# A change to a kernel

A Trainium2 kernel in raw Bass. Each change is traced through the code before it is run; then its result is given, and at the end why.

## The inputs

From the reference program:

~~~python
D_MODEL = 1024
BATCH = 1
SEQ = 1024
DEPTH = 1
DEC_BATCH = 8
DEC_SEQ = 8
PAST_LEN = 4096
PAGE_SIZE = 128
N_HEADS = 8
KV_HEADS = 2
HPG = N_HEADS // KV_HEADS
HEAD_DIM = 64
ATT_W = N_HEADS * HEAD_DIM
KV_W = KV_HEADS * HEAD_DIM
N_BRANCH = 3
L_CMP = 32
L_SEL = 64
CMP_PER_SEL = L_SEL // L_CMP
N_SEL = 16
N_FORCED = 3
N_TOP = N_SEL - N_FORCED
WINDOW = 512
Q_BLK = 128
SCALE = HEAD_DIM ** -0.5
ROT_DIM = HEAD_DIM // 4
ROPE_THETA = 500000.0
POOL_WINDOWS = (2, 4, 8, 16)
POOL_GROUPS = len(POOL_WINDOWS)
POOL_W = D_MODEL - ATT_W
POOL_GC = POOL_W // POOL_GROUPS
POOL_HIST = max(POOL_WINDOWS) - 1
MIX_W = ATT_W + POOL_W
OFF_KVC = ATT_W
OFF_KVS = OFF_KVC + 2 * KV_W
OFF_KVW = OFF_KVS + 2 * KV_W
OFF_GATE = OFF_KVW + 2 * KV_W
OFF_POOL = OFF_GATE + N_HEADS * N_BRANCH
IN_W = OFF_POOL + POOL_W
D_FF = -(-8 * D_MODEL // (3 * 256)) * 256
EPS = 1e-6
NEG = -1e30
kernel_name = 'nsa_pool_parallel_hybrid_step'
_drawn_inputs = setup_inputs
def setup_inputs(seed: int = 0) -> dict:
    key = jax.random.key(seed)
    ks = jax.random.split(key, 24)
    n_pages = PAST_LEN // PAGE_SIZE
    n_pool = (5 * DEC_BATCH * n_pages + 3) // 4
    win_buf = min(WINDOW, PAST_LEN)
    nrm = jax.random.normal
    f32 = jnp.float32
    page_table = jax.random.permutation(ks[7], n_pool)[:DEC_BATCH * n_pages]
    page_table = page_table.reshape(DEC_BATCH, n_pages).astype(jnp.int32)
    return {
        'x_prompt': nrm(ks[0], (BATCH, SEQ, D_MODEL), f32),
        'x_sample': nrm(ks[1], (DEC_BATCH, DEC_SEQ, D_MODEL), f32),
        'cache_kv_cmp': nrm(ks[2], (DEPTH, n_pool, PAGE_SIZE, 2, KV_HEADS, HEAD_DIM), f32),
        'cache_kv_sel': nrm(ks[3], (DEPTH, n_pool, PAGE_SIZE, 2, KV_HEADS, HEAD_DIM), f32),
        'cache_kv_win': nrm(ks[4], (DEPTH, DEC_BATCH, win_buf, 2, KV_HEADS, HEAD_DIM), f32),
        'state_pool': nrm(ks[5], (DEPTH, DEC_BATCH, POOL_HIST, POOL_W), f32),
        'page_table': page_table,
        'g_pre_mix': 1.0 + 0.1 * nrm(ks[8], (DEPTH, D_MODEL), f32),
        'g_post_mix': 1.0 + 0.1 * nrm(ks[9], (DEPTH, D_MODEL), f32),
        'g_pre_ffn': 1.0 + 0.1 * nrm(ks[10], (DEPTH, D_MODEL), f32),
        'g_post_ffn': 1.0 + 0.1 * nrm(ks[11], (DEPTH, D_MODEL), f32),
        'w_in': nrm(ks[12], (DEPTH, D_MODEL, IN_W), f32) * D_MODEL ** -0.5,
        'cmp_pos': (1.0 + 0.1 * nrm(ks[13], (DEPTH, L_CMP, 2, HEAD_DIM), f32)) / L_CMP,
        'w_cmp': nrm(ks[14], (DEPTH, 2, HEAD_DIM, HEAD_DIM), f32) * HEAD_DIM ** -0.5,
        'w_pool': nrm(ks[15], (DEPTH, POOL_GROUPS, POOL_GC, POOL_GC), f32) * POOL_GC ** -0.5,
        'pool_scale': 1.0 + 0.1 * nrm(ks[16], (DEPTH, POOL_W), f32),
        'w_out': nrm(ks[17], (DEPTH, MIX_W, D_MODEL), f32) * MIX_W ** -0.5,
        'w_gate': nrm(ks[18], (DEPTH, D_MODEL, D_FF), f32) * D_MODEL ** -0.5,
        'w_up': nrm(ks[19], (DEPTH, D_MODEL, D_FF), f32) * D_MODEL ** -0.5,
        'w_down': nrm(ks[20], (DEPTH, D_FF, D_MODEL), f32) * D_FF ** -0.5,
    }
def setup_inputs(seed=0):
    import zlib
    import numpy as np
    out = dict(_drawn_inputs(seed))
    spreads = {}
    factors = {'cmp_pos': 7.414}
    for name, (base, spread) in spreads.items():
        noise = np.random.default_rng([zlib.crc32(name.encode()), seed]).standard_normal(out[name].shape)
        drawn = base * np.exp(spread * noise) if base else spread * noise
        out[name] = __import__('jax').numpy.asarray(drawn.astype(out[name].dtype))
    for name, factor in factors.items():
        out[name] = (out[name] * factor).astype(out[name].dtype)
    return out
~~~

## The kernel

This version passes the check below. Parts that the changes do not touch are left out, as marked.

~~~python
from contextlib import ExitStack
import concourse.bass as bass
from concourse import mybir
F32 = mybir.dt.float32
I32 = mybir.dt.int32
U32 = mybir.dt.uint32
ALU = mybir.AluOpType
ACT = mybir.ActivationFunctionType
AX = mybir.AxisListType.X
P = 128
D = 1024
KD = D // P
SEQ = 1024
NT = SEQ // P
SB, ST = 8, 8
NS = SB * ST
TOK = SEQ + NS
TILES = NT + 1
# ... lines 19 to 22 left out
H, G, HPG, HD = 8, 2, 4, 64
ATT = H * HD
KV = G * HD
KVR = 2 * KV
LC, LS = 32, 64
WIN = 512
PW = 512
HIST = 15
NC_P = SEQ // LC
NC_S = PAST // LC
NBLK = PAST // LS
NGATE = H * 3
INW = ATT + 3 * KVR + NGATE + PW
ZKV = 3 * KVR + NGATE
# ... lines 37 to 41 left out
ROT = 16
PCOL = HIST + SEQ + SB * (HIST + ST)
CL = 4
NCH = LC // CL
# ... lines 46 to 55 left out
def constants():
# ... lines 57 to 91 left out
    kb, kt = r // 8, r % 8
# ... lines 93 to 97 left out
class Chain:
    def __init__(self, eng, sem):
        self.eng, self.sem, self.base, self.n = eng, sem, 0, 0
# ... lines 101 to 104 left out
    def loop(self, count, per):
        start = self.base + self.n
        return start, start + count * per
    def at(self, base):
        self.base, self.n = base, 0
def program(nc, a, out):
    ctx = ExitStack()
    with ctx:
        sem_names = {}
        def sem(name):
            if name not in sem_names:
                sem_names[name] = ctx.enter_context(nc.semaphore(name))
            return sem_names[name]
        arena = ctx.enter_context(nc.sbuf_tensor("arena", [P, 52400], F32))
        psum = ctx.enter_context(nc.psum_tensor("psum", [P, 8, 512], F32))
        u_dram = nc.dram_tensor("u_dram", (TILES * P, PW), F32, kind="Internal").ap()
        class Region:
            def __init__(self, start):
                self.at = start
# ... lines 124 to 140 left out
        z_all = keep(TILES, ZKV)
        qT = keep(TILES, HPG, P)
        ksT = keep(TILES * P)
        kwT = keep(TILES * P)
# ... lines 145 to 163 left out
        mixT = r2(KD, TOK)
# ... lines 165 to 167 left out
        ckT_p = r2(NC_P)
        cv_p = r2(KV)
# ... lines 170 to 178 left out
        work_at = r2.at
        rs = Region(work_at - LC * KVR)
# ... lines 181 to 185 left out
        sumT = rs(2 * SB, P)
        ck_s = rs(2 * SB, HD)
        ck_p = rs(G, HD)
        rope_a = rs(2 * SB, ROT)
        rope_b = rs(2 * SB, ROT)
        cmp_m = rs(SB)
# ... lines 192 to 207 stand in the diff
        raw_sel[1] = rq(LC, KVR)
        s_all = rq(PAST + 2 * NS + WIN)
        kT_cur = [rq(4 * P) for _ in range(2)]
# ... lines 211 to 228 left out
        def const(name):
            o, w = CONST[name]
            return cst[:, o:o + w] if o < NEARLY else late[:, o - NEARLY:o - NEARLY + w]
        ident = const("ident")
# ... lines 233 to 254 left out
        def bank(b):
            return psum[:, b, :]
# ... lines 257 to 262 stand in the diff
            eng.wait_ge(uT_saved, TILES + 1)
            eng.wait_ge(kT_saved, TILES + 1)
            eng.wait_ge(z_saved, TILES + 1)
            for s in range(2):
                eng.wait_ge(cmp_loaded[s], 16 * (SB * NCH // 2 + 1))
# ... lines 268 to 279 left out
        def setup_pe(pe):
# ... lines 281 to 322 left out
            pe.wait_ge(setup_dve_done, 9)
            for h in range(2):
# ... lines 325 to 330 stand in the diff
            act.wait_ge(setup_pe_done, 1)
            step_hist = uT[:, :, HIST + SEQ:PCOL].rearrange("p k (b c) -> p k b c", b=SB)[:, :, :, 0:HIST]
# ... lines 333 to 336 left out
            nc.scalar.activation(sumT[:, 0:SB, :], psum[:, 2:4, :].rearrange("p a (b n) -> p (a b) n", n=P), ACT.Copy).then_inc(setup_act_done, 1)
            act.wait_ge(setup_pe_done, 5)
            nc.scalar.activation(cv_s, psum[:, 4:6, :].rearrange("p a (b n) -> p (a b) n", n=P), ACT.Copy).then_inc(setup_act_done, 1)
            act.wait_ge(setup_pe_done, 6)
# ... lines 341 to 346 stand in the diff
            dve.wait_ge(setup_loaded, SETUP_LOADS)
            for c in range(2):
# ... lines 349 to 353 left out
            gates = z_all[:, :, ZKV - NGATE:ZKV]
# ... lines 355 to 384 left out
            scores = psum[0:NS, 0:2, :].rearrange("p a (b n) -> p (a b) n", n=P)
            step(nc.vector.tensor_reduce(cmp_m[0:NS, :], scores, AX, ALU.max))
            nc.vector.tensor_tensor(p_cmp[0:NS], scores, cmp_m[0:NS, :].unsqueeze(2).broadcast_to([NS, SB, P]),
                                    ALU.subtract).then_inc(setup_dve_done, 1)
            dve.wait_ge(p_exp, 1)
            step(nc.vector.tensor_reduce(cmp_l[0:NS, :], p_cmp[0:NS], AX, ALU.add))
            step(nc.vector.tensor_scalar(cmp_l[0:NS, :], cmp_l[0:NS, :], 1e-30, None, ALU.max))
# ... lines 392 to 397 stand in the diff
            step(nc.vector.tensor_reduce(cand[0][0:NS, :, 0:NCAND],
                                         psum[0:NS, 2:4, :].rearrange("p a (b n c) -> p (a b) n c", n=NBLK, c=2)[:, :, 1:NBLK - 1, :],
# ... lines 400 to 412 left out
            step(ins)
            step(nc.vector.memset(sel_mask, 0.0))
# ... lines 415 to 421 stand in the diff
                nc.gpsimd.tensor_copy(v_new[0:NS, c, :], z_all[0:NS, NT, c0 + KV:c0 + 2 * KV])
            nc.gpsimd.tensor_copy(kT_new[:, 0, :], ksT[:, SEQ:TOK])
            nc.gpsimd.tensor_copy(kT_new[:, 1, :], kwT[:, SEQ:TOK]).then_inc(new_saved, 1)
# ... lines 425 to 427 left out
            for k in range(4):
# ... lines 429 to 436 left out
                step(nc.gpsimd.tensor_tensor(uT[:, k, HIST:PCOL], src[:, HIST:PCOL], uT[:, k, HIST:PCOL], ALU.subtract))
            nc.gpsimd.memset(pool_a[0][:, 0:1], 0.0).then_inc(pool_means, 1)
# ... lines 439 to 447 stand in the diff
                b0 = k % 2 * 3
                for h in range(2):
# ... lines 450 to 453 left out
        def pooling_act(act):
            for k in range(4):
                act.wait_ge(y_done, k + 1)
                nc.scalar.activation(mixT[:, 4 + k, :], psum[:, k % 2 * 3:k % 2 * 3 + 3, :].rearrange("p a n -> p (a n)")[:, 0:TOK],
                                     ACT.Copy, scale=scale_cols[:, k:k + 1]).then_inc(y_saved, 1)
# ... lines 459 to 658 stand in the diff
        k_turned, kT_ready, chunk_done, chunk_saved = sem("k_turned"), sem("kT_ready"), sem("chunk_done"), sem("chunk_saved")
        top_ready, w_ready, pt_done, sample_pv, sample_mixed, o_turned, sample_saved = (sem(n) for n in (
            "top_ready", "w_ready", "pt_done", "sample_pv", "sample_mixed", "o_turned", "sample_saved"))
        pt_saved = [sem(f"pt_saved{x}") for x in range(2)]
        NKC = PAST // 512
# ... lines 664 to 677 left out
        def sample_pool(pool):
            def load(b, s):
                for h in range(2):
                    nc.gpsimd.tensor_copy(sel_cur[s][h][:], sel_idx[:, bass.ds(b * 2 + h, 1)]).then_inc(sel_cur_ready, 1)
                pool.wait_ge(sel_cur_ready, b * 2 + 2)
                pool.sem_inc(sel_due, 1)
                for h in range(2):
                    nc.gpsimd.indirect_dma_start(raw_sel[s][:, h * LC // 2:(h + 1) * LC // 2, :].rearrange("p c r -> p (c r)"), None,
                                                 sel_rows, bass.IndirectOffsetOnAxis(ap=sel_cur[s][h][:], axis=0)).then_inc(sel_loaded[s], 16)
            def rows(b, s):
                nc.gpsimd.tensor_copy(q_s[s], q_bd[:, bass.ds(b, 1), :].rearrange("p a n -> p (a n)"))
                nc.gpsimd.tensor_copy(pc_s[s][0:NS], p_cmp[0:NS, bass.ds(b, 1), :].rearrange("p a n -> p (a n)")).then_inc(rows_ready, 1)
            pool.wait_ge(setup_dve_done, 10)
            load(0, 0)
            tokens_over(pool)
            pool.wait_ge(o_used, NPASS + 2)
            for s in range(2):
                rows(s, s)
# ... lines 696 to 706 left out
        def sample_pe(pe):
            pe.wait_ge(y_saved, 4)
            pe.wait_ge(new_saved, 1)
            def sample(m, s):
# ... lines 711 to 713 left out
                def turn(c):
                    x = (s + c) % 2
                    pe.wait_ge(kT_ready, m * 18 + (9 * s + c + 1))
                    if c == NKC:
                        pe.wait_ge(win_loaded[s], m * 16 + 16)
                    src = raw_win[s] if c == NKC else raw_sel[s][:, 4 * c:4 * c + 4, :]
                    for r in range(4):
                        ins = pe.transpose(bank(4 + x)[:, r * P:(r + 1) * P], src[:, r, 0:KV], ident)
                    ins.then_inc(k_turned, 1)
                def scores(c):
                    y = c % 2
                    pe.wait_ge(chunk_saved, m * 20 + (10 * s + c + 1))
                    if c <= NKC:
                        pe.wait_ge(kT_ready, m * 18 + (9 * s + c + 3))
                        pe.matmul(bank(y)[0:NS, :], q_s[s], kT_cur[(s + c) % 2], start=True, stop=True).then_inc(chunk_done, 1)
                    else:
                        pe.matmul(bank(y)[0:NS, 0:2 * NS], q_s[s], kT_new.rearrange("p c n -> p (c n)"), start=True, stop=True).then_inc(chunk_done, 1)
# ... lines 731 to 736 left out
                def turn_p(q):
                    x, half, _ = pt_group(m, s, q)
# ... lines 739 to 754 left out
                def values(q):
                    x, half, _ = pt_group(m, s, q)
                    pe.wait_ge(pt_saved[x], half + 2)
                    if q == 0:
                        pe.wait_ge(sample_mixed, b + 1)
                    pe.sem_inc(pe_due, 1)
                    if q < 4:
                        for r in range(8):
                            pe.matmul(O[:, 0:KV], pT_s[x][:, r, :], raw_sel[s][:, q * 8 + r, KV:2 * KV], start=(q + r == 0), stop=False)
                        return
                    pe.matmul(O[:, 0:KV], pT_s[x][0:NS, 0, :], v_new[0:NS, 0, :], start=False, stop=True)
                    pe.matmul(O[:, KV:2 * KV], pT_s[x][0:NS, 1, :], v_new[0:NS, 1, :], start=True, stop=False)
                    for r in range(4):
                        pe.matmul(O[:, KV:2 * KV], pT_s[x][:, 2 + r, :], raw_win[s][:, r, KV:2 * KV], start=False, stop=(r == 3))
                    pe.matmul(O[:, 2 * KV:3 * KV], pT_s[x][:, 6, :], cv_s[:, bass.ds(b, 1), :].rearrange("p a n -> p (a n)"),
                              start=True, stop=True).then_inc(sample_pv, 1)
# ... lines 771 to 793 left out
        def sample_act(act):
            copy = lambda o, x: nc.scalar.activation(o, x, ACT.Copy)
            tokens_over(act)
            with act.Fori(0, SB // 2) as m:
                for s in range(2):
# ... lines 799 to 804 left out
                    for q, (c0, c1) in enumerate(PARTS):
                        nc.scalar.activation(s_all[0:NS, c0:c1], s_all[0:NS, c0:c1], ACT.Exp, bias=neg_s[0:NS, q // 4:q // 4 + 1],
                                             accum_out=sum_s[0:NS, q:q + 1]).then_inc(w_ready, 1)
                    save_p(act, copy, 1, m, s)
        def sample_dve(dve, step):
            tokens_over(dve)
            per = (NKC + 2) + 8
            start, end = step.loop(SB, per)
            with dve.Fori(0, SB // 2) as m:
                for s in range(2):
# ... lines 815 to 844 left out
                    gate = lambda r: g_mix[0:NS, bass.ds(b, 1), r:r + 1].rearrange("p a n -> p (a n)")
# ... lines 846 to 856 left out
                    for g in range(G):
                        r = slice(32 * g, 32 * g + 32)
                        ins = nc.vector.scalar_tensor_tensor(o_s[r, :], bank(6)[r, 2 * KV + g * HD:2 * KV + (g + 1) * HD], coef_s[r, 4:5], o_s[r, :], ALU.mult, ALU.add)
                    ins.then_inc(sample_mixed, 1)
# ... lines 861 to 867 stand in the diff
        rf = Region(tokens_at)
# ... lines 869 to 876 left out
        w_out = rt(KD, D)
# ... lines 878 to 896 left out
        out_loaded, res_loaded = sem("out_loaded"), [sem("res_loaded0"), sem("res_loaded1")]
# ... lines 898 to 903 left out
        def attention_over(eng):
            eng.wait_ge(sample_saved, SB)
            eng.wait_ge(y_saved, 4)
            eng.wait_ge(win_loaded[0], 16 * SB // 2)
            eng.wait_ge(win_loaded[1], 16 * SB // 2)
        def rows_of(t):
# ... lines 910 to 916 stand in the diff
            w_v = [a[n].rearrange("l (k p) f -> p (l k) f", p=P) for n in ("w_gate", "w_up")]
            def load_gu(f, s):
                for w in range(2):
                    sp.dma_start(w_gu[s][w], w_v[w][:, :, bass.ds(f * P, P)]).then_inc(gu_loaded[s], 16)
# ... lines 921 to 957 left out
        def ffn_pool(pool):
            attention_over(pool)
            def slot_mix(t, s):
                n = rows_of(t)
                pool.wait_ge(o_done, t + 1)
                nc.gpsimd.tensor_copy(mix_slot[s][:, :, 0:n], mixT[:, :, bass.ds(t * P, n)]).then_inc(mix_ready, 1)
            in_order(pool, slot_mix)
            pool.wait_ge(down_saved, 3 * KD + 6)
            def slot_f(t, s):
                n = rows_of(t)
                pool.wait_ge(f_turned, t + 1)
# ... lines 969 to 975 stand in the diff
                if isinstance(t, int) and t == NT:
# ... lines 977 to 982 left out
            def turn(t, s):
                n = rows_of(t)
                pe.wait_ge(xn_ready, t + 1)
                if isinstance(t, int) and t:
                    pe.wait_ge(h2_ready, t)
                for k in range(KD):
                    ins = pe.transpose(bank(4 + k // 4)[:, k % 4 * P:k % 4 * P + n], xn[s][0:n, k * P:(k + 1) * P], ident[0:n, 0:n])
                ins.then_inc(h2_turned, 1)
# ... lines 991 to 1039 left out
        def ffn_act(act):
# ... lines 1041 to 1054 left out
            start, end = step.loop(NT, 2)
# ... lines 1056 to 1076 left out
            start, end = step.loop(NT, 1)
# ... lines 1078 to 1080 left out
                    norm_f(m * 2 + s, s)
            step.at(end)
# ... lines 1083 to 1089 stand in the diff
                return x1[0:n, t, :] if isinstance(t, int) else x1[0:n, bass.ds(t, 1), :].rearrange("p a d -> p (a d)")
            def residual(t, s, loads):
# ... lines 1092 to 1114 left out
            start, end = step.loop(6, 3)
# ... lines 1116 to 1142 left out
            start, end = step.loop(NT, 2)
# ... lines 1144 to 1149 left out
        block = ctx.enter_context(nc.Block())
        @block.sync
        def _(sp):
# ... lines 1153 to 1210 left out
        def _(pool):
# ... lines 1212 to 1383 left out
            def turn(t, s):
                pe.wait_ge(x_scaled, t + 1)
                for k in range(KD):
                    ins = pe.transpose(xT_ps[:, k, :], x_slot[s][:, k * P:(k + 1) * P], ident)
                ins.then_inc(xT_done, 1)
# ... lines 1389 to 1451 left out
~~~

## The check

Each version is built for the chip and then run in the instruction-level simulator with its race detector on. The run must end, and the outputs must be finite and agree with the reference within bounds. A version can fail by a data race, a semaphore race, a deadlock, NaN or inf, wrong values, a read of memory that it has not written, or a refusal by the build. The simulator fills memory that was never written with NaN and refuses most reads of bytes that still belong to an earlier tile. The race detector takes semaphore waits and drains, with what follows from them, as order. Queue order serves between TensorE's matmuls and transposes, except in the row-tile case below; on another engine it does not order a compute instruction's write after an earlier compute instruction's read, whatever the distance. It also counts as data races, when nothing orders them, two engines on one PSUM bank and 32-partition quadrant, reads included; two matmuls from different row tiles of one tiling mode into one bank and quadrant; and two Pool instructions in which different Q7 cores both read or both write the same 16 partitions, the cores being counted from each operand's start partition. A wait on an engine's compute instruction covers its earlier compute instructions. Most reads of SBUF or PSUM bytes last written under another tensor's name are refused, padding included.

## Change 1, to the kernel above

~~~diff
--- before.py
+++ after.py
@@ -192,16 +192,20 @@
         cmp_l = rs(SB)
         pick = rs(SB, NGATE)
         m8 = rs(2 * SB, 8)
+        cv_bd = rs(G, HPG * HD)
+        cmp_neg = rs(NT * H)
+        cmp_sum = rs(NT * H)
         assert rs.at <= work_at
+        pcT = sumT
         over = Region(work_at - LC * KVR + 2 * HD + PW)
         cand = [over(SB, NBLK + 1) for _ in range(3)]
         rp = Region(work_at)
         probs = [rp(SEQ) for _ in range(2)]
+        p_cmp_p = arena[:, work_at:work_at + NT * H * NC_P].rearrange("p (t g n) -> p t g n", t=NT, g=G)
         pT = [rp(4, P) for _ in range(2)]
         q_cur = rp(P)
-        o_mix = rp(H * HD)
         neg_m = rp(4)
-        row_sum = rp(6)
+        row_sum = rp(4)
         coef = rp(4)
         pool_a = [summ.rearrange("p b r -> p (b r)")[:, 0:PCOL], rp(PCOL)]
         rq = Region(tokens_at)
@@ -257,6 +261,8 @@
         zeroed, setup_loaded, consts_loaded = sem("zeroed"), sem("setup_loaded"), sem("consts_loaded")
         setup_pe_done, setup_dve_done, setup_act_done = sem("setup_pe_done"), sem("setup_dve_done"), sem("setup_act_done")
         gate_exp, gates_ready, q_bd_ready, p_exp = sem("gate_exp"), sem("gates_ready"), sem("q_bd_ready"), sem("p_exp")
+        pc_scored, pc_less, pc_exp, pc_turned, pcT_saved, pc_applied = (sem(n) for n in (
+            "pc_scored", "pc_less", "pc_exp", "pc_turned", "pcT_saved", "pc_applied"))
         new_saved, hist_in, pool_means = sem("new_saved"), sem("hist_in"), sem("pool_means")
         def projection_over(eng):
             eng.wait_ge(uT_done, TILES)
@@ -325,6 +331,25 @@
                 ins = pe.matmul(bank(2 + h)[0:NS, :], const("jsum")[0:NS, :],
                                 p_cmp[0:NS, 4 * h:4 * h + 4, :].rearrange("p b n -> p (b n)"), start=True, stop=True)
             ins.then_inc(setup_pe_done, 1)
+            for i in range(NT):
+                for g in range(G):
+                    for j in range(HPG):
+                        c = (i % 2) * 256 + (g * HPG + j) * NC_P
+                        ins = pe.matmul(bank(4 + i // 2)[:, c:c + NC_P], qT[g * HD:(g + 1) * HD, i, j, :],
+                                        ckT_p[g * HD:(g + 1) * HD, :], start=True, stop=True)
+            ins.then_inc(pc_scored, 1)
+            pe.wait_ge(pc_exp, 1)
+            for i in range(NT):
+                for g in range(G):
+                    c = (i % 2) * 256 + g * P
+                    ins = pe.transpose(bank(4 + i // 2)[:, c:c + P], p_cmp_p[:, i, g, :], ident)
+            ins.then_inc(pc_turned, 1)
+            pe.wait_ge(setup_dve_done, 10)
+            pe.wait_ge(pcT_saved, 1)
+            for i in range(NT):
+                for g in range(G):
+                    ins = pe.matmul(bank(i)[:, g * 256:(g + 1) * 256], pcT[:, 2 * i + g, :], cv_bd[:, g, :], start=True, stop=True)
+            ins.then_inc(pc_applied, 1)
         def setup_act(act):
             projection_over(act)
             nc.scalar.activation(z_all[:, :, ZKV - NGATE:ZKV], z_all[:, :, ZKV - NGATE:ZKV], ACT.Exp, scale=-1.0).then_inc(gate_exp, 1)
@@ -341,6 +366,10 @@
             nc.scalar.activation(ckT_s, psum[:, 2:4, :].rearrange("p a (b n) -> p (a b) n", n=P), ACT.Copy).then_inc(setup_act_done, 1)
             act.wait_ge(setup_dve_done, 8)
             nc.scalar.activation(p_cmp[0:NS], p_cmp[0:NS], ACT.Exp).then_inc(p_exp, 1)
+            act.wait_ge(pc_less, 1)
+            nc.scalar.activation(p_cmp_p, p_cmp_p, ACT.Exp).then_inc(pc_exp, 1)
+            act.wait_ge(pc_turned, 1)
+            nc.scalar.activation(pcT.rearrange("p a n -> p (a n)"), psum[:, 4:8, :].rearrange("p a n -> p (a n)"), ACT.Copy).then_inc(pcT_saved, 1)
         def setup_dve(dve, step, rotate):
             projection_over(dve)
             nc.vector.memset(w_cmp, 0.0).then_inc(zeroed, 1)
@@ -392,6 +421,21 @@
             step(nc.vector.reciprocal(cmp_l[0:NS, :], cmp_l[0:NS, :]))
             nc.vector.tensor_tensor(p_cmp[0:NS], p_cmp[0:NS], cmp_l[0:NS, :].unsqueeze(2).broadcast_to([NS, SB, P]),
                                     ALU.mult).then_inc(setup_dve_done, 1)
+            by_head = lambda x: x.rearrange("p (t h) -> p t h", t=NT).unsqueeze(3).broadcast_to([P, NT, H, NC_P])
+            pc = p_cmp_p.rearrange("p t g (j n) -> p t (g j) n", n=NC_P)
+            dve.wait_ge(pc_scored, 1)
+            for i in range(NT):
+                ins = nc.vector.tensor_tensor(pc[:, i], bank(4 + i // 2)[:, i % 2 * 256:(i % 2 + 1) * 256].rearrange("p (h n) -> p h n", n=NC_P),
+                                              const("cmp_mask")[:, i * NC_P:(i + 1) * NC_P].unsqueeze(1).broadcast_to([P, H, NC_P]), ALU.add)
+            step(ins)
+            step(nc.vector.tensor_reduce(cmp_neg.rearrange("p (t h) -> p t h", t=NT), pc, AX, ALU.max))
+            step(nc.vector.tensor_scalar(cmp_neg, cmp_neg, -1e29, None, ALU.max))
+            nc.vector.tensor_tensor(pc, pc, by_head(cmp_neg), ALU.subtract).then_inc(pc_less, 1)
+            step(nc.vector.memset(cv_bd, 0.0))
+            for g in range(G):
+                for j in range(HPG):
+                    ins = nc.vector.tensor_copy(cv_bd[j * NC_P:(j + 1) * NC_P, g, j * HD:(j + 1) * HD], cv_p[0:NC_P, g * HD:(g + 1) * HD])
+            step(ins)
             NCAND = NBLK - 2
             dve.wait_ge(setup_pe_done, 9)
             step(nc.vector.memset(cand[0][0:NS, :, NCAND:NBLK + 1], -2.0))
@@ -415,7 +459,21 @@
             step(nc.vector.tensor_scalar(
                 sel_mask[0:NS, :, 2:P - 2].rearrange("p b (n c) -> p b n c", c=2),
                 cand[2][0:NS, :, 0:NCAND].unsqueeze(3).broadcast_to([NS, SB, NCAND, 2]), -0.5, NEG, ALU.is_ge, ALU.mult))
+            dve.wait_ge(pc_exp, 1)
+            step(nc.vector.tensor_reduce(cmp_sum.rearrange("p (t h) -> p t h", t=NT), pc, AX, ALU.add))
+            step(nc.vector.tensor_scalar(cmp_sum, cmp_sum, 1e-30, None, ALU.max))
+            step(nc.vector.reciprocal(cmp_sum, cmp_sum))
+            step(nc.vector.tensor_tensor(cmp_sum.rearrange("p (t h) -> p t h", t=NT), cmp_sum.rearrange("p (t h) -> p t h", t=NT),
+                                         z_all[:, 0:NT, ZKV - NGATE:ZKV].rearrange("p t (h r) -> p t h r", r=3)[:, :, :, 0], ALU.mult))
             nc.vector.memset(coef, 0.0).then_inc(setup_dve_done, 1)
+            dve.wait_ge(pc_applied, 1)
+            for i in range(NT):
+                for g in range(G):
+                    c = i * H + g * HPG
+                    ins = nc.vector.tensor_tensor(mixT[:, 0:HPG, i * P + g * HD:i * P + (g + 1) * HD],
+                                                  bank(i)[:, g * 256:(g + 1) * 256].rearrange("p (j d) -> p j d", j=HPG),
+                                                  cmp_sum[:, c:c + HPG].unsqueeze(2).broadcast_to([P, HPG, HD]), ALU.mult)
+            ins.then_inc(setup_dve_done, 1)
         def setup_pool(pool, step):
             projection_over(pool)
             for c, c0 in enumerate((KVR, 2 * KVR)):
@@ -439,9 +497,8 @@
         y_done, y_saved = sem("y_done"), sem("y_saved")
         def pooling_pe(pe):
             pe.wait_ge(pool_means, 1)
-            pe.wait_ge(o_used, NPASS + 2)
-            pe.wait_ge(pT_saved[0], NGROUP // 2 + 1)
-            pe.wait_ge(pT_saved[1], NGROUP // 2 + 1)
+            pe.wait_ge(heads_saved[0], NT // 2)
+            pe.wait_ge(heads_saved[1], NT // 2)
             for k in range(4):
                 if k >= 2:
                     pe.wait_ge(y_saved, k - 1)
@@ -459,200 +516,214 @@
         s_done, m_ready, p_ready, t_done, pv_done, o_used, q_ready = (sem(n) for n in (
             "s_done", "m_ready", "p_ready", "t_done", "pv_done", "o_used", "q_ready"))
         pT_saved = [sem(f"pT_saved{x}") for x in range(2)]
-        CMP_AT = 640
-        NPASS = 16 * NT
+        NPASS = 0
         class QTile:
-            def __init__(self, i, group0):
+            def __init__(self, i, pass0, group0):
                 self.i = i
-                self.nsel = i + 1
-                self.nwin = min(i + 1, WIN // P + 1)
-                self.win0 = i + 1 - self.nwin
-                sel = [("sel", n, n * P) for n in range(self.nsel)]
-                win = [("win", self.win0 + n, n * P) for n in range(self.nwin)] + [("cmp", 0, CMP_AT)]
-                cut = lambda x: [x[n:n + 4] for n in range(0, len(x), 4)]
-                self.groups = [cut(sel), cut(sel), cut(win), cut(win)]
+                self.keys = {"sel": (0, i + 1), "win": (max(0, i - WIN // P), min(i + 1, WIN // P + 1))}
+                if i < 4:
+                    self.passes = [[("sel", 0), ("sel", 1)], [("win", 0), ("win", 1)]]
+                else:
+                    self.passes = [[("sel", 0)], [("sel", 1)], [("win", 0)], [("win", 1)]]
+                self.np = len(self.passes)
+                self.pass0 = pass0
+                self.groups = []
+                for units in self.passes:
+                    blocks = []
+                    for u, (kind, g) in enumerate(units):
+                        k0, n = self.keys[kind]
+                        blocks += [(u, kind, g, k0 + m, u * 512 + m * P) for m in range(n)]
+                    self.groups.append([blocks[m:m + 4] for m in range(0, len(blocks), 4)])
                 self.per_j = sum(len(g) for g in self.groups)
                 assert self.per_j % 2 == 0
                 self.group0 = group0
-                self.tail = group0 + HPG * self.per_j
+            def count(self, j, p):
+                return j * self.np + (self.pass0 + p)
             def group(self, j, p, n):
                 k = self.group0 + sum(len(g) for g in self.groups[:p]) + n
                 return k % 2, j * (self.per_j // 2) + k // 2, j * self.per_j + k
         q_tiles = []
+        n_groups = 0
         for i in range(NT):
-            q_tiles.append(QTile(i, q_tiles[-1].tail + 1 if q_tiles else 0))
-        NGROUP = q_tiles[-1].tail + 1
+            q_tiles.append(QTile(i, NPASS, n_groups))
+            NPASS += HPG * q_tiles[-1].np
+            n_groups += HPG * q_tiles[-1].per_j
+        heads_turned, heads_saved = [sem("heads_turned0"), sem("heads_turned1")], [sem("heads_saved0"), sem("heads_saved1")]
+        def later(qt, j, p, d):
+            p += d
+            while qt is not None and p >= qt.np:
+                p -= qt.np
+                if isinstance(j, int) and j == HPG - 1:
+                    qt, j = (q_tiles[qt.i + 1], 0) if qt.i + 1 < NT else (None, 0)
+                else:
+                    j = j + 1
+            return None if qt is None else (qt, j, p)
+        def every_pass(eng, step_of, chain=None):
+            for qt in q_tiles:
+                if chain is not None:
+                    per = step_of.steps(qt)
+                    start, end = chain.loop(HPG - 1, per)
+                with eng.Fori(0, HPG - 1) as j:
+                    if chain is not None:
+                        chain.at(start + j * per)
+                    for p in range(qt.np):
+                        step_of(qt, j, p)
+                    if chain is not None:
+                        assert chain.n == per, (chain.n, per)
+                if chain is not None:
+                    chain.at(end)
+                for p in range(qt.np):
+                    step_of(qt, HPG - 1, p)
         def prompt_pe(pe):
-            pe.wait_ge(setup_dve_done, 10)
-            for qt in q_tiles:
-                i = qt.i
-                def scores(j, p):
-                    g = p % 2
+            pe.wait_ge(setup_dve_done, 11)
+            def scores(qt, j, p):
+                x = p % 2
+                if p == 0:
+                    pe.wait_ge(q_ready, j + (4 * qt.i + 1))
+                pe.wait_ge(p_ready, qt.count(j, p) + 1)
+                for u, (kind, g) in enumerate(qt.passes[p]):
                     rows = slice(g * HD, (g + 1) * HD)
-                    pe.wait_ge(p_ready, j * 4 + (16 * i + p + 1))
-                    S = psum[:, 2 * g:2 * g + 2, :].rearrange("p a n -> p (a n)")
-                    kT, k0, n = (ksT, 0, qt.nsel) if p < 2 else (kwT, qt.win0, qt.nwin)
+                    kT = ksT if kind == "sel" else kwT
+                    k0, n = qt.keys[kind]
                     for c in range(0, n * P, 512):
                         w = min(512, n * P - c)
-                        ins = pe.matmul(S[:, c:c + w], q_cur[rows, :], kT[rows, k0 * P + c:k0 * P + c + w], start=True, stop=True)
-                    if p >= 2:
-                        ins = pe.matmul(S[:, CMP_AT:CMP_AT + NC_P], q_cur[rows, :], ckT_p[rows, :], start=True, stop=True)
-                    ins.then_inc(s_done, 1)
-                def values(j, p):
-                    g = p % 2
-                    cols = slice(g * HD, (g + 1) * HD)
-                    groups = qt.groups[p]
-                    pe.wait_ge(p_ready, j * 4 + (16 * i + p + 3))
-                    def turn(n):
-                        x, half, _ = qt.group(j, p, n)
-                        pe.wait_ge(pT_saved[x], half + 1)
-                        for m, (kind, _, c) in enumerate(groups[n]):
-                            w = NC_P if kind == "cmp" else P
-                            ins = pe.transpose(bank(4 + x)[0:w, m * P:(m + 1) * P], probs[g][:, c:c + w], ident)
-                        ins.then_inc(t_done, 1)
-                    def apply(n):
-                        x, half, _ = qt.group(j, p, n)
-                        pe.wait_ge(pT_saved[x], half + 2)
-                        if n == 0:
-                            pe.wait_ge(o_used, j * 4 + (16 * i + p + 1))
-                        for m, (kind, kt, _) in enumerate(groups[n]):
-                            if kind == "cmp":
-                                ins = pe.matmul(bank(6 + g)[:, HD:2 * HD], pT[x][0:NC_P, m, :], cv_p[0:NC_P, cols], start=True, stop=True)
-                            else:
-                                c0 = (KVR if kind == "sel" else 2 * KVR) + KV + g * HD
-                                first = kt == (0 if kind == "sel" else qt.win0)
-                                ins = pe.matmul(bank(6 + g)[:, 0:HD], pT[x][:, m, :], z_all[:, kt, c0:c0 + HD],
-                                                start=first, stop=(kt == i))
-                        if n == len(groups) - 1:
-                            ins.then_inc(pv_done, 1)
-                    for n in range(len(groups)):
-                        turn(n)
-                        if n:
-                            apply(n - 1)
-                    apply(len(groups) - 1)
-                with pe.Fori(0, HPG) as j:
-                    pe.wait_ge(q_ready, j + (4 * i + 1))
-                    scores(j, 0)
-                    scores(j, 1)
-                    values(j, 0)
-                    scores(j, 2)
-                    values(j, 1)
-                    scores(j, 3)
-                    values(j, 2)
-                    values(j, 3)
-                pe.wait_ge(o_used, 16 * (i + 1) + 2)
-                x = qt.tail % 2
-                pe.wait_ge(pT_saved[x], qt.tail // 2 + 1)
-                for k in range(4):
-                    ins = pe.transpose(bank(4 + x)[:, k * P:(k + 1) * P], o_mix[:, k * P:(k + 1) * P], ident)
-                ins.then_inc(t_done, 1)
+                        ins = pe.matmul(bank(2 * x + u + c // 512)[:, 0:w], q_cur[rows, :],
+                                        kT[rows, k0 * P + c:k0 * P + c + w], start=True, stop=True)
+                ins.then_inc(s_done, 1)
+            def values(qt, j, p):
+                x = p % 2
+                groups = qt.groups[p]
+                pe.wait_ge(p_ready, qt.count(j, p) + 3)
+                def turn(n):
+                    y, half, _ = qt.group(j, p, n)
+                    pe.wait_ge(pT_saved[y], half + 1)
+                    for m, block in enumerate(groups[n]):
+                        ins = pe.transpose(bank(4 + y)[:, m * P:(m + 1) * P], probs[x][:, block[4]:block[4] + P], ident)
+                    ins.then_inc(t_done, 1)
+                def apply(n):
+                    y, half, _ = qt.group(j, p, n)
+                    pe.wait_ge(pT_saved[y], half + 2)
+                    if n == 0:
+                        pe.wait_ge(o_used, qt.count(j, p) + 1)
+                    for m, (u, kind, g, kt, _) in enumerate(groups[n]):
+                        c0 = (KVR if kind == "sel" else 2 * KVR) + KV + g * HD
+                        ins = pe.matmul(bank(6 + x)[:, u * HD:(u + 1) * HD], pT[y][:, m, :], z_all[:, kt, c0:c0 + HD],
+                                        start=(kt == qt.keys[kind][0]), stop=(kt == qt.i))
+                    if n == len(groups) - 1:
+                        ins.then_inc(pv_done, 1)
+                for n in range(len(groups)):
+                    turn(n)
+                    if n:
+                        apply(n - 1)
+                apply(len(groups) - 1)
+            def step_of(qt, j, p):
+                values(qt, j, p)
+                ahead = later(qt, j, p, 2)
+                if ahead:
+                    scores(*ahead)
+            scores(q_tiles[0], 0, 0)
+            scores(q_tiles[0], 0, 1)
+            every_pass(pe, step_of)
+            pe.wait_ge(o_used, NPASS + 2)
+            pe.wait_ge(pT_saved[0], n_groups // 2 + 1)
+            pe.wait_ge(pT_saved[1], n_groups // 2 + 1)
+            for i in range(NT):
+                y = i % 2
+                if i >= 2:
+                    pe.wait_ge(heads_saved[y], i // 2)
+                for k in range(HPG):
+                    ins = pe.transpose(bank(4 + y)[:, k * P:(k + 1) * P], mixT[:, k, i * P:(i + 1) * P], ident)
+                ins.then_inc(heads_turned[y], 1)
         def save_group(eng, copy, qt, j, p, n):
-            x, _, k = qt.group(j, p, n)
+            y, _, k = qt.group(j, p, n)
+            full = len(qt.groups[p][n])
             eng.wait_ge(t_done, k + 1)
-            kinds = [b[0] for b in qt.groups[p][n]]
-            full = sum(kd != "cmp" for kd in kinds)
-            if full:
-                ins = copy(pT[x][:, 0:full, :].rearrange("p m n -> p (m n)"), bank(4 + x)[:, 0:full * P])
-            if "cmp" in kinds:
-                ins = copy(pT[x][0:NC_P, full, :], bank(4 + x)[0:NC_P, full * P:(full + 1) * P])
-            ins.then_inc(pT_saved[x], 1)
+            copy(pT[y][:, 0:full, :].rearrange("p m n -> p (m n)"), bank(4 + y)[:, 0:full * P]).then_inc(pT_saved[y], 1)
         def save_groups(eng, copy, mine, qt, j, p):
-            for n in range(len(qt.groups[p])):
-                if qt.group(0, p, n)[0] == mine:
-                    save_group(eng, copy, qt, j, p, n)
-        def save_mixed(eng, copy, mine, qt):
-            if qt.tail % 2 == mine:
-                eng.wait_ge(t_done, qt.tail + 1)
-                copy(mixT[:, 0:4, qt.i * P:(qt.i + 1) * P], bank(4 + mine).rearrange("p (k n) -> p k n", k=4)).then_inc(pT_saved[mine], 1)
+            return [n for n in range(len(qt.groups[p])) if qt.group(0, p, n)[0] == mine]
+        def save_heads(eng, copy, mine):
+            for i in range(mine, NT, 2):
+                eng.wait_ge(heads_turned[mine], i // 2 + 1)
+                copy(mixT[:, 0:4, i * P:(i + 1) * P], bank(4 + mine).rearrange("p (k n) -> p k n", k=4)).then_inc(heads_saved[mine], 1)
         def prompt_act(act):
             copy = lambda o, x: nc.scalar.activation(o, x, ACT.Copy)
-            act.wait_ge(setup_dve_done, 10)
+            act.wait_ge(setup_dve_done, 11)
             copy(q_cur, qT[:, 0, 0, :]).then_inc(q_ready, 1)
             qT_flat = qT.rearrange("p t j n -> p (t j) n")
-            for qt in q_tiles:
-                i = qt.i
-                def soften(j, p):
-                    g = p % 2
-                    S = psum[:, 2 * g:2 * g + 2, :].rearrange("p a n -> p (a n)")
-                    n = (qt.nsel if p < 2 else qt.nwin) * P
-                    act.wait_ge(m_ready, j * 4 + (16 * i + p + 1))
-                    ins = nc.scalar.activation(probs[g][:, 0:n], S[:, 0:n], ACT.Exp, bias=neg_m[:, g:g + 1],
-                                               accum_out=row_sum[:, p:p + 1])
-                    if p >= 2:
-                        ins = nc.scalar.activation(probs[g][:, CMP_AT:CMP_AT + NC_P], S[:, CMP_AT:CMP_AT + NC_P], ACT.Exp,
-                                                   bias=neg_m[:, 2 + g:3 + g], accum_out=row_sum[:, 4 + g:5 + g])
-                    ins.then_inc(p_ready, 1)
-                with act.Fori(0, HPG) as j:
-                    soften(j, 0)
-                    soften(j, 1)
-                    save_groups(act, copy, 1, qt, j, 0)
-                    soften(j, 2)
-                    save_groups(act, copy, 1, qt, j, 1)
-                    soften(j, 3)
-                    act.wait_ge(s_done, j * 4 + (16 * i + 4))
-                    copy(q_cur, qT_flat[:, bass.ds(j + (4 * i + 1), 1), :].rearrange("p a n -> p (a n)")).then_inc(q_ready, 1)
-                    save_groups(act, copy, 1, qt, j, 2)
-                    save_groups(act, copy, 1, qt, j, 3)
-                save_mixed(act, copy, 1, qt)
+            def soften(qt, j, p):
+                x = p % 2
+                act.wait_ge(m_ready, qt.count(j, p) + 1)
+                for u, (kind, g) in enumerate(qt.passes[p]):
+                    n = qt.keys[kind][1] * P
+                    S = psum[:, 2 * x:2 * x + 2, :].rearrange("p a n -> p (a n)")[:, u * 512:u * 512 + n]
+                    ins = nc.scalar.activation(probs[x][:, u * 512:u * 512 + n], S, ACT.Exp, bias=neg_m[:, 2 * x + u:2 * x + u + 1],
+                                               accum_out=row_sum[:, 2 * x + u:2 * x + u + 1])
+                ins.then_inc(p_ready, 1)
+                if p == qt.np - 1:
+                    copy(q_cur, qT_flat[:, bass.ds(j + (4 * qt.i + 1), 1), :].rearrange("p a n -> p (a n)")).then_inc(q_ready, 1)
+            def step_of(qt, j, p):
+                nxt, ahead = later(qt, j, p, 1), later(qt, j, p, 2)
+                mine = save_groups(act, copy, 1, *nxt) if nxt else []
+                for n in mine[:1]:
+                    save_group(act, copy, *nxt, n)
+                if ahead:
+                    soften(*ahead)
+                for n in mine[1:]:
+                    save_group(act, copy, *nxt, n)
+            soften(q_tiles[0], 0, 0)
+            soften(q_tiles[0], 0, 1)
+            for n in save_groups(act, copy, 1, q_tiles[0], 0, 0):
+                save_group(act, copy, q_tiles[0], 0, 0, n)
+            every_pass(act, step_of)
+            save_heads(act, copy, 1)
         def prompt_dve(dve, step):
             copy = nc.vector.tensor_copy
-            for qt in q_tiles:
-                i = qt.i
-                def highest(j, p):
-                    g = p % 2
-                    S = psum[:, 2 * g:2 * g + 2, :].rearrange("p a n -> p (a n)")
-                    n = qt.nsel if p < 2 else qt.nwin
-                    dve.wait_ge(s_done, j * 4 + (16 * i + p + 1))
-                    diag = S[:, (n - 1) * P:n * P]
-                    ins = nc.vector.tensor_tensor(diag, diag, const("causal"), ALU.add)
-                    if p >= 2:
-                        cmp = S[:, CMP_AT:CMP_AT + NC_P]
-                        ins = nc.vector.tensor_tensor(cmp, cmp, const("cmp_mask")[:, i * NC_P:(i + 1) * NC_P], ALU.add)
-                        if i >= WIN // P:
-                            ins = nc.vector.tensor_tensor(S[:, 0:P], S[:, 0:P], const("far"), ALU.add)
-                    step(ins)
-                    ins = nc.vector.tensor_reduce(neg_m[:, g:g + 1], S[:, 0:n * P], AX, ALU.max, negate=True)
-                    if p >= 2:
-                        step(nc.vector.tensor_reduce(neg_m[:, 2 + g:3 + g], cmp, AX, ALU.max, negate=True))
-                        ins = nc.vector.tensor_scalar(neg_m[:, 2 + g:3 + g], neg_m[:, 2 + g:3 + g], 1e29, None, ALU.min)
-                    ins.then_inc(m_ready, 1)
-                def mix(j, p):
-                    g = p % 2
-                    dve.wait_ge(pv_done, j * 4 + (16 * i + p + 1))
-                    head = o_mix.rearrange("p (h d) -> p h d", h=H)[:, bass.ds(j + 4 * g, 1), :].rearrange("p a d -> p (a d)")
-                    def weight(c, branch, total):
-                        gate = z_all[:, i, bass.ds(j * 3 + (ZKV - NGATE + 12 * g + branch), 1)]
-                        step(nc.vector.reciprocal(coef[:, c:c + 1], total))
-                        step(nc.vector.tensor_tensor(coef[:, c:c + 1], coef[:, c:c + 1], gate, ALU.mult))
-                    if p < 2:
-                        weight(0, 1, row_sum[:, p:p + 1])
-                        nc.vector.tensor_scalar(head, bank(6 + g)[:, 0:HD], coef[:, 0:1], None, ALU.mult).then_inc(o_used, 1)
-                    else:
-                        weight(1, 2, row_sum[:, p:p + 1])
-                        step(nc.vector.tensor_scalar(row_sum[:, 4 + g:5 + g], row_sum[:, 4 + g:5 + g], 1e-30, None, ALU.max))
-                        weight(2, 0, row_sum[:, 4 + g:5 + g])
-                        step(nc.vector.scalar_tensor_tensor(head, bank(6 + g)[:, 0:HD], coef[:, 1:2], head, ALU.mult, ALU.add))
-                        nc.vector.scalar_tensor_tensor(head, bank(6 + g)[:, HD:2 * HD], coef[:, 2:3], head, ALU.mult,
-                                                       ALU.add).then_inc(o_used, 1)
-                per = 2 * 1 + 2 * 2 + 2 * 2 + 2 * 6
-                start, end = step.loop(HPG, per)
-                with dve.Fori(0, HPG) as j:
-                    step.at(start + j * per)
-                    highest(j, 0)
-                    highest(j, 1)
-                    save_groups(dve, copy, 0, qt, j, 0)
-                    highest(j, 2)
-                    save_groups(dve, copy, 0, qt, j, 1)
-                    mix(j, 0)
-                    highest(j, 3)
-                    save_groups(dve, copy, 0, qt, j, 2)
-                    mix(j, 1)
-                    save_groups(dve, copy, 0, qt, j, 3)
-                    mix(j, 2)
-                    mix(j, 3)
-                    assert step.n == per, step.n
-                step.at(end)
-                save_mixed(dve, copy, 0, qt)
+            def highest(qt, j, p):
+                x = p % 2
+                units = qt.passes[p]
+                kind, _ = units[0]
+                n = qt.keys[kind][1]
+                nu = len(units)
+                dve.wait_ge(s_done, qt.count(j, p) + 1)
+                S = psum[:, 2 * x:2 * x + 2, :]
+                if nu == 1:
+                    S = S.rearrange("p a n -> p (a n)").unsqueeze(1)
+                diag = S[:, :, (n - 1) * P:n * P]
+                ins = nc.vector.tensor_tensor(diag, diag, const("causal").unsqueeze(1).broadcast_to([P, nu, P]), ALU.add)
+                if kind == "win" and qt.i >= WIN // P:
+                    far = S[:, :, 0:P]
+                    ins = nc.vector.tensor_tensor(far, far, const("far").unsqueeze(1).broadcast_to([P, nu, P]), ALU.add)
+                step(ins)
+                nc.vector.tensor_reduce(neg_m[:, 2 * x:2 * x + nu], S[:, :, 0:n * P], AX, ALU.max, negate=True).then_inc(m_ready, 1)
+            def mix(qt, j, p):
+                x = p % 2
+                units = qt.passes[p]
+                nu = len(units)
+                kind, g0 = units[0]
+                dve.wait_ge(pv_done, qt.count(j, p) + 1)
+                gates = z_all[:, qt.i, ZKV - NGATE:ZKV].rearrange("p (g c) -> p g c", g=G)[:, g0:g0 + nu, bass.ds(j * 3 + (1 if kind == "sel" else 2), 1)]
+                step(nc.vector.reciprocal(coef[:, 2 * x:2 * x + nu], row_sum[:, 2 * x:2 * x + nu]))
+                step(nc.vector.tensor_tensor(coef[:, 2 * x:2 * x + nu].unsqueeze(2), coef[:, 2 * x:2 * x + nu].unsqueeze(2), gates, ALU.mult))
+                for u, (_, g) in enumerate(units):
+                    head = mixT[:, bass.ds(j, 1), qt.i * P + g * HD:qt.i * P + (g + 1) * HD].rearrange("p a d -> p (a d)")
+                    ins = nc.vector.scalar_tensor_tensor(head, bank(6 + x)[:, u * HD:(u + 1) * HD], coef[:, 2 * x + u:2 * x + u + 1],
+                                                         head, ALU.mult, ALU.add)
+                ins.then_inc(o_used, 1)
+            def step_of(qt, j, p):
+                nxt, ahead = later(qt, j, p, 1), later(qt, j, p, 2)
+                mix(qt, j, p)
+                if ahead:
+                    highest(*ahead)
+                if nxt:
+                    for n in save_groups(dve, copy, 0, *nxt):
+                        save_group(dve, copy, *nxt, n)
+            step_of.steps = lambda qt: 3 * qt.np
+            highest(q_tiles[0], 0, 0)
+            highest(q_tiles[0], 0, 1)
+            for n in save_groups(dve, copy, 0, q_tiles[0], 0, 0):
+                save_group(dve, copy, q_tiles[0], 0, 0, n)
+            every_pass(dve, step_of, step)
+            save_heads(dve, copy, 0)
         sel_rows = a["cache_kv_sel"].rearrange("l n (r c) k g d -> (l n r) (c k g d)", c=LC // 2)
         sel_loaded, win_loaded = [sem("sel_loaded0"), sem("sel_loaded1")], [sem("win_loaded0"), sem("win_loaded1")]
         sel_cur_ready, sel_due, rows_ready = sem("sel_cur_ready"), sem("sel_due"), sem("rows_ready")
@@ -861,7 +932,7 @@
                     dve.wait_ge(o_turned, b + 1)
                     for h in range(2):
                         ins = nc.vector.tensor_copy(mixT[h * HD:(h + 1) * HD, 0:4, bass.ds(b * ST + SEQ, ST)],
-                                                    bank(7)[0:HD, 0:NS].rearrange("p (k h t) -> p k h t", k=4, h=2)[:, :, h, :])
+                                                    bank(7)[0:HD, h * 32:(h + 1) * 32].rearrange("p (k t) -> p k t", k=4))
                     ins.then_inc(sample_saved, 1)
                     assert step.n == per, step.n
             step.at(end)
@@ -910,7 +981,10 @@
             return NS if isinstance(t, int) and t == NT else P
         def ffn_sp(sp):
             attention_over(sp)
-            sp.dma_start(w_out, a["w_out"].rearrange("l (k p) n -> p (l k) n", p=P)).then_inc(out_loaded, 16)
+            for g in range(G):
+                sp.dma_start(w_out[g * HD:(g + 1) * HD, 0:4, :],
+                             a["w_out"][0, g * HPG * HD:(g + 1) * HPG * HD, :].rearrange("(j d) n -> d j n", d=HD)).then_inc(out_loaded, 16)
+            sp.dma_start(w_out[:, 4:8, :], a["w_out"][0, ATT:ATT + PW, :].rearrange("(k p) n -> p k n", p=P)).then_inc(out_loaded, 16)
             sp.dma_start(g_row, a["g_post_mix"].broadcast_to([P, D])).then_inc(out_loaded, 16)
             for s in range(2):
                 sp.dma_start(x_res[s], x_prompt[s]).then_inc(res_loaded[s], 16)
@@ -969,7 +1043,7 @@
                 nc.gpsimd.tensor_copy(f_slot[s][:, :, 0:n], fT[:, :, bass.ds(t * P, n)]).then_inc(f_ready, 1)
             in_order(pool, slot_f)
         def ffn_pe(pe):
-            pe.wait_ge(out_loaded, 32)
+            pe.wait_ge(out_loaded, 64)
             def project(t, s):
                 n = rows_of(t)
                 pe.wait_ge(mix_ready, t + 1)
@@ -1083,7 +1157,7 @@
             norm_f(NT, 0)
         def ffn_dve(dve, step):
             attention_over(dve)
-            dve.wait_ge(out_loaded, 32)
+            dve.wait_ge(out_loaded, 64)
             def wide(s, n):
                 return psum[0:n, 2 * s:2 * s + 2, :].rearrange("p a n -> p (a n)")
             def x1_of(t, n):
~~~

### Trace

1. Hunks in order.
 - Allocation: `cv_bd`, `cmp_neg`, `cmp_sum` join `rs`; `pcT = sumT`; `p_cmp_p` views `work_at`; `o_mix` goes; `row_sum` shrinks.
 - Semaphores: six `pc_*`/`pcT_saved`.
 - `setup_pe`: batched compressed scores into banks 4-7, transposes into banks 4-7, products into banks 0-7.
 - `setup_act`: one Exp over `p_cmp_p`, one copy to `pcT`.
 - `setup_dve`: mask, max, subtract, `cv_bd`, sums, gates, an 11th `setup_dve_done` after writing `mixT`.
 - `pooling_pe`: waits on `heads_saved` instead of `o_used`/`pT_saved`.
 - Prompt attention: passes of 2 or 4 per head, a skewed pipeline, accumulation in `mixT`, final transposes.
 - Sample copy, `w_out` load and `out_loaded` follow a new head order.

2. Sizes. `p_cmp_p` is 8·8·32 = 2048 words from `work_at`; `probs` is 2·1024 = 2048 from the same place. `pT` and `pool_a[1]` lie behind it, so Pool's running means do not meet it. ACT first writes `probs` after `setup_dve_done` 11, beyond the last read of `p_cmp_p`. `row_sum` needs columns 2x+u, at most 3, so 4 words suffice.

3. New batched scores on PE. For i=0, j=0, g=0: output `bank(4)[:, 0:32]`, operands `qT[0:64, ...]` and `ckT_p[0:64, :]`. For g=1, j=0: c = 128, output `bank(4)[:, 128:160]`, operands at partitions 64-127. The last pair, i=7, uses bank 7 at 256 and 384 likewise. Question: are the two g halves in different row tiles of one bank? Contraction is 64 rows, starting at 0 for g=0 and 64 for g=1, so these are the row tiles (0) and (64) of the same 64-row mode. Each writes all 128 partitions, hence all four quadrants of bank 4.

4. Does anything order them? The loop holds matmuls only; the one increment, `pc_scored`, follows all 64, and no wait stands between g=0's fourth matmul and g=1's first. Queue order on TensorE does not serve across row tiles: the Trainium skill's PSUM page says different row tiles cannot access one bank at the same time, that software must synchronise them, and that such writes raise the collision error or give silently wrong sums. Disjoint columns do not help, since the conflict goes by bank and quadrant. The check counts exactly this as a data race. By contrast the new prompt `scores` puts g=0 and g=1 of a pass in `bank(2 * x + u + ...)`, banks 2x and 2x+1, and single-unit passes alternate x. The setup loop lacks that separation. This is a finding.

5. Earlier users of banks 4-7: ACT copied `cv_s` out of banks 4:6. PE waited `setup_dve_done` 9, which follows DVE's `p_exp` wait, an ACT instruction after that copy. Closed by those two waits.

6. Chain through `pc_*`. DVE masks into `pc` after `pc_scored`, subtracts, increments `pc_less`; ACT Exp increments `pc_exp`; PE transposes 16 blocks into banks 4-7, whose readers were the DVE adds, all earlier than `pc_less`. Block (i,g) lands at flat column i·256+g·128 = (2i+g)·128, matching `pcT[:, 2 * i + g, :]`. Rows j·32+n match `cv_bd`'s partitions. The products overwrite banks 0-7: banks 2-3 were read by the candidate reduction, before count 10; banks 4-7 by ACT, before `pcT_saved`. Consistent in values.

7. Lifetime of the `rs` region. `rs = Region(work_at - LC * KVR)` spans the 8192 words below `work_at`. `raw_sel[1] = rq(LC, KVR)` has that size; the allocation of `raw_sel[0]` is in left-out lines, but the size of the overlay suggests it sits there. `sample_pool` still has `pool.wait_ge(setup_dve_done, 10)` followed by `load(0, 0)`, which writes `raw_sel[0]` by DMA. Formerly 10 ended setup. Now, after 10, PE still reads `pcT` and `cv_bd`, and DVE reads `cmp_sum` for step 11. The prompt waits went to 11, this one did not. If the overlay is as it appears, this is a second race, from the DMA against PE and DVE.

8. `pcT = sumT` against `cand`. `over` starts 640 words into the region and `cand` takes 3·8·65 = 1560 words. ACT writes `pcT` after `pc_turned` alone, while DVE may still be selecting candidates. Whether `sumT` covers 640 to 2200 depends on left-out lines 181 to 185; left open.

9. Prompt counts. i<4: np=2, `NPASS` gains 8 each; i>=4: np=4, 16 each; total 32+64 = 96. np is even, so x = p%2 alternates across heads and tiles. First pass: `values` waits `p_ready` 3, that is two initial counts plus one soften; `scores` two passes ahead waits count+1, so its predecessor in the same x has been softened, provided the two initial increments stand as before in unseen lines. Middle, i=4, j=0, p=0: count is 32 = 4·8. For `q_cur`, ACT overwrites it after softening the head's last pass, whose scores were finished; next head's scores wait `q_ready`. For one head of i=7: `sel` has 8 blocks, two groups per pass; `win` has 5, two groups; per_j = 8, even.

10. `mixT` rows: DVE seeds, adds per pass, PE waits `o_used` 98 before transposing, the savers wait `heads_turned`. Chunk k holds rows g·64+d for head (g,k); the new `w_out` load uses `(j d) n -> d j n` per g, in agreement. The sample copy takes columns h·32+(k,t), also in agreement. Four loads give 64 on `out_loaded`. `pooling_pe` waits both `heads_saved` at 4, so banks 4 and 5 are free before it uses banks 0-5. These hunks hold.

11. Weighing. The row-tile conflict in step 4 is shown entirely in printed lines, is present on every schedule, and comes earliest, in setup. The load in step 7 would come afterwards and is of the same kind. Values otherwise line up and no wait cycle appeared. The forecast is a data race, first reported on PSUM bank 4 between the g=0 and g=1 score matmuls.

Verdict before the run: it fails with a data race (chance of passing: 5 in 100).

### Result

The version failed with a data race.

~~~text
PsumBankConflict: PSUM bank conflict (core 0): PE WRITE(psum) and the earlier PE WRITE(psum) both use PSUM bank 4, partitions 0-31, and nothing orders them: the earlier instruction is PE instruction #529 and engine PE is only synchronized with PE instructions through #523. PSUM collision: two Tensor Engine matmuls from different row tiles (stationary operands at SBUF partitions 0 and 64, tiling mode 64x128) write the same PSUM bank quadrant (partitions 0-127 and 0-127) without ordering. The PE array runs different row tiles of one tiling mode concurrently; on trn2 this is NRT error 1004 (PSUM_COLLISION) at 4 or more fp32 columns per matmul and silently wrong sums at 1-2 columns.
Prior Instruction I-4678 :  PE Matmult out=[dt.float32@psum_set+2144:[[4096, 128], [1, 32]]] in=[dt.float32@arena_set+33187:[[52400, 64], [1, 32]], dt.float32@arena_set+8711:[[52400, 64], [1, 128]]] start_tensor_calc=True stop_tensor_calc=True tile_size=(64, 128) tile_position=(0, 0) 
Current Instruction I-4679 :  PE Matmult out=[dt.float32@psum_set+2176:[[4096, 128], [1, 32]]] in=[dt.float32@arena_set+3386787:[[52400, 64], [1, 32]], dt.float32@arena_set+3361927:[[52400, 64], [1, 128]]] start_tensor_calc=True stop_tensor_calc=True tile_size=(64, 128) tile_position=(64, 0) 
~~~

## Trying a fix

Steps 3 and 4 found this. I-4678 and I-4679 are j=3 of g=0 and j=0 of g=1 at i=0, at bank 4 columns 96 and 128 (2144, 2176). Steps 7 and 8 leave likely overlays behind, so their two waits are mended too.

~~~diff
--- before.py
+++ after.py
@@ -335,6 +335,6 @@
                 for g in range(G):
                     for j in range(HPG):
-                        c = (i % 2) * 256 + (g * HPG + j) * NC_P
-                        ins = pe.matmul(bank(4 + i // 2)[:, c:c + NC_P], qT[g * HD:(g + 1) * HD, i, j, :],
+                        c = (i % 4) * P + j * NC_P
+                        ins = pe.matmul(bank(4 + 2 * g + i // 4)[:, c:c + NC_P], qT[g * HD:(g + 1) * HD, i, j, :],
                                         ckT_p[g * HD:(g + 1) * HD, :], start=True, stop=True)
             ins.then_inc(pc_scored, 1)
@@ -370,4 +370,5 @@
             nc.scalar.activation(p_cmp_p, p_cmp_p, ACT.Exp).then_inc(pc_exp, 1)
             act.wait_ge(pc_turned, 1)
+            act.wait_ge(setup_dve_done, 10)
             nc.scalar.activation(pcT.rearrange("p a n -> p (a n)"), psum[:, 4:8, :].rearrange("p a n -> p (a n)"), ACT.Copy).then_inc(pcT_saved, 1)
         def setup_dve(dve, step, rotate):
@@ -426,6 +427,8 @@
             dve.wait_ge(pc_scored, 1)
             for i in range(NT):
-                ins = nc.vector.tensor_tensor(pc[:, i], bank(4 + i // 2)[:, i % 2 * 256:(i % 2 + 1) * 256].rearrange("p (h n) -> p h n", n=NC_P),
-                                              const("cmp_mask")[:, i * NC_P:(i + 1) * NC_P].unsqueeze(1).broadcast_to([P, H, NC_P]), ALU.add)
+                for g in range(G):
+                    ins = nc.vector.tensor_tensor(pc[:, i, g * HPG:(g + 1) * HPG, :],
+                                                  bank(4 + 2 * g + i // 4)[:, i % 4 * P:(i % 4 + 1) * P].rearrange("p (h n) -> p h n", n=NC_P),
+                                                  const("cmp_mask")[:, i * NC_P:(i + 1) * NC_P].unsqueeze(1).broadcast_to([P, HPG, NC_P]), ALU.add)
             step(ins)
             step(nc.vector.tensor_reduce(cmp_neg.rearrange("p (t h) -> p t h", t=NT), pc, AX, ALU.max))
@@ -759,5 +762,5 @@
                 nc.gpsimd.tensor_copy(q_s[s], q_bd[:, bass.ds(b, 1), :].rearrange("p a n -> p (a n)"))
                 nc.gpsimd.tensor_copy(pc_s[s][0:NS], p_cmp[0:NS, bass.ds(b, 1), :].rearrange("p a n -> p (a n)")).then_inc(rows_ready, 1)
-            pool.wait_ge(setup_dve_done, 10)
+            pool.wait_ge(setup_dve_done, 11)
             load(0, 0)
             tokens_over(pool)
~~~

Banks 4 and 5 now take scores of g=0 only, banks 6 and 7 those of g=1, four tiles of 128 columns per bank, and DVE reads them at the same places. ACT's new wait needs nothing that follows `pcT_saved`, and count 11 needs nothing from `load`, so no printed cycle arises. The risk is a further fault in the large rewrite of the prompt part or in left-out overlays. Chance of passing: 72 in 100.

The patched version passed the check.

The run passes, so the bank split clears the fault in the simulator; the patched version was not run on a chip. The split is a cure, and all the batched scores stay. The two waits, tested in no run alone, rest on guesses at left-out lines. ACT's wait for count 10 is more order than the printed lines call for: its copy to `pcT` can no longer overlap the candidate selection. Pool's wait for 11 puts the first `load` after DVE's last setup writes to `mixT`.

## Why change 1 failed

The deciding rule is in the check and the Trainium skill's PSUM page: matmuls from different row tiles of one tiling mode must not write one bank and quadrant unsynchronised, whatever their columns. Before the change each pass wrote its scores, the compressed ones included, to banks 2g and 2g+1, so each g had banks of its own. A chip would be harmed: at 32 columns per matmul, the page gives error 1004.

The trace in hindsight. The forecast was right, and step 4 decided it. Step 7's possible second fault, Pool's `load(0, 0)` after count 10, was never reached in the failing run; that step guessed where `raw_sel[0]` lies, and the patched version waits for 11 there. Step 8's doubt also rested on left-out lines, and the patched version's pass does not settle it, since ACT now waits for count 10. Steps 5 and 9 leaned on unseen lines as well: other users of banks 4-7, and the two initial `p_ready` increments.

To carry over. When matmuls with operands at different start partitions are batched into one loop, list the PSUM bank and quadrants that each row tile writes: two row tiles of one tiling mode need separate banks, separate quadrants of a bank, or a wait or an explicit drain between them, whatever columns they write.
